# A change to a kernel

A Trainium2 kernel in Tile for eight cores. Each change is traced through the code before it is run; then its result is given, and at the end why.

## The inputs

From the reference program:

~~~python
D_MODEL = 1024
BATCH = 1
SEQ = 512
DEPTH = 2
MLA_HEADS = 8
MLA_NOPE = 64
MLA_ROPE = 32
MLA_V = 64
Q_LORA = 384
KV_LORA = 256
ROPE_BASE = 10000.0
DSA_HEADS = 8
DSA_DIM = 64
IDX_HEADS = 8
IDX_DIM = 32
TOPK_MAX = 256
D_MIX = MLA_HEADS * MLA_V + DSA_HEADS * DSA_DIM
N_EXPERTS = 16
N_GROUPS = 4
EXPERTS_PER_GROUP = N_EXPERTS // N_GROUPS
TOP_K_EXPERTS = 2
GROUP_SCORE_K = 2
D_FF_EXPERT = 512
ALPHA = (2.0 * DEPTH) ** 0.25
BETA = (8.0 * DEPTH) ** -0.25
Q_BLOCK = 128
LN_EPS = 1e-5
RMS_EPS = 1e-6
SPLIT_SIZES = (Q_LORA, KV_LORA, MLA_ROPE, DSA_HEADS * DSA_DIM, DSA_DIM, DSA_DIM,
               IDX_HEADS * IDX_DIM, IDX_DIM, IDX_HEADS)
SPLIT_POINTS = tuple(int(v) for v in np.cumsum(SPLIT_SIZES)[:-1])
IN_COLS = int(sum(SPLIT_SIZES))
DSA_V_START = int(sum(SPLIT_SIZES[:5]))
kernel_name = 'hybrid_mla_dsa_grouped_moe_deepnorm'
_drawn_inputs = setup_float32
def setup_float32(seed: int = 0) -> dict:
    key = jax.random.key(0)
    ks = jax.random.split(key, 20)
    f32 = jnp.float32
    nrm = lambda k, shape, s: jax.random.normal(k, shape, f32) * s
    col_scale = np.ones((IN_COLS,), np.float32)
    col_scale[DSA_V_START:DSA_V_START + DSA_DIM] = BETA
    w_in = nrm(ks[1], (DEPTH, D_MODEL, IN_COLS), D_MODEL ** -0.5) * jnp.asarray(col_scale)
    return {
        'x': jax.random.normal(ks[0], (BATCH, SEQ, D_MODEL), f32),
        'w_in': w_in,
        'q_norm_g': 1.0 + nrm(ks[2], (DEPTH, Q_LORA), 0.02),
        'w_q_up': nrm(ks[3], (DEPTH, Q_LORA, MLA_HEADS * (MLA_NOPE + MLA_ROPE)), Q_LORA ** -0.5),
        'kv_norm_g': 1.0 + nrm(ks[4], (DEPTH, KV_LORA), 0.02),
        'w_uk': nrm(ks[5], (DEPTH, KV_LORA, MLA_HEADS * MLA_NOPE), KV_LORA ** -0.5),
        'w_uv': nrm(ks[6], (DEPTH, KV_LORA, MLA_HEADS * MLA_V), BETA * KV_LORA ** -0.5),
        'w_o': nrm(ks[7], (DEPTH, D_MIX, D_MODEL), BETA * D_MIX ** -0.5),
        'ln1_g': 1.0 + nrm(ks[8], (DEPTH, D_MODEL), 0.02),
        'ln1_b': nrm(ks[9], (DEPTH, D_MODEL), 0.02),
        'router_w': nrm(ks[10], (D_MODEL, N_EXPERTS), D_MODEL ** -0.5),
        'router_bias': nrm(ks[11], (N_EXPERTS,), 0.01),
        'w_gate': nrm(ks[12], (DEPTH, N_EXPERTS, D_MODEL, D_FF_EXPERT), BETA * D_MODEL ** -0.5),
        'w_up': nrm(ks[13], (DEPTH, N_EXPERTS, D_MODEL, D_FF_EXPERT), BETA * D_MODEL ** -0.5),
        'w_down': nrm(ks[14], (DEPTH, N_EXPERTS, D_FF_EXPERT, D_MODEL), BETA * D_FF_EXPERT ** -0.5),
        'ln2_g': 1.0 + nrm(ks[15], (DEPTH, D_MODEL), 0.02),
        'ln2_b': nrm(ks[16], (DEPTH, D_MODEL), 0.02),
    }
def setup_float32(seed=0):
    import zlib
    import numpy as np
    out = dict(_drawn_inputs(seed))
    spreads = {}
    factors = {'q_norm_g': 8.0, 'kv_norm_g': 8.0, 'router_bias': 3.895}
    for name, (base, spread) in spreads.items():
        noise = np.random.default_rng([zlib.crc32(name.encode()), seed]).standard_normal(out[name].shape)
        drawn = base * np.exp(spread * noise) if base else spread * noise
        out[name] = __import__('jax').numpy.asarray(drawn.astype(out[name].dtype))
    for name, factor in factors.items():
        out[name] = (out[name] * factor).astype(out[name].dtype)
    return out
def setup_inputs():
    return {k: jnp.asarray(v).astype(jnp.bfloat16) for k, v in setup_float32(0).items()}
~~~

## The kernel

This version passes the check below. Parts that the changes do not touch are left out, as marked.

~~~python
import numpy as np
import ml_dtypes
import concourse.bass as bass
from concourse import mybir
BF = mybir.dt.bfloat16
F16 = mybir.dt.float16
F32 = mybir.dt.float32
AF = mybir.ActivationFunctionType
OP = mybir.AluOpType
AX = mybir.AxisListType
HAND = {mybir.EngineType.PE, mybir.EngineType.DVE, mybir.EngineType.Activation}
GROUPS = [list(range(8))]
DEPTH = 2
ALPHA = (2.0 * DEPTH) ** 0.25
NEG = -1.0e30
SLOTS = (0, 128, 256, 384)
CORES = ("core_a", "core_b", "hbm")
def input_shard_spec():
    return {
        "w_gate": (None, CORES, None, None),
        "w_up": (None, CORES, None, None),
        "w_down": (None, CORES, None, None),
    }
def _consts():
# ... lines 25 to 33 left out
    for r in range(8):
# ... lines 35 to 37 left out
        C = np.concatenate([c, c], 0)
        S = np.concatenate([-s, s], 0)
# ... lines 40 to 70 left out
    p2 = np.zeros((128, 256), np.float32)
# ... lines 72 to 75 left out
def kernel(tc, ins, outs):
# ... lines 77 to 79 left out
    cf_d = nc.inline_tensor(cf_np, name="c_f32")
    cb_d = nc.inline_tensor(cb_np, name="c_bf")
    cp_d = nc.inline_tensor(cp_np, name="c_pay")
    cg_d = nc.inline_tensor(cg_np, name="c_g")
    p2_d = nc.inline_tensor(p2_np, name="c_p2")
    pid = nc.sync.partition_id()
    ds = bass.ds
    V, A, G, PE = nc.vector, nc.scalar, nc.gpsimd, nc.tensor
    with tc.sbuf_pool(name="cst", bufs=1) as cst, tc.sbuf_pool(name="wts", bufs=1) as wp, \
# ... lines 89 to 92 left out
        def T(shape, dtype, name, pool=ap, bufs=1):
            tag = share.get(name, name)
            if tag not in full:
                return pool.tile(shape, dtype, name=name, tag=tag, bufs=bufs)
            fs, fd = full[tag]
            t = pool.tile(fs, fd, name=name, tag=tag, bufs=bufs)
            n = int(np.prod(shape[1:]))
            v = t[0:shape[0], :]
            if fd != dtype:
                v = v.bitcast(dtype)
            v = v[:, 0:n]
            if len(shape) == 3:
                v = v.rearrange("p (a b) -> p a b", a=shape[1])
            elif len(shape) == 4:
                v = v.rearrange("p (a b c) -> p a b c", a=shape[1], b=shape[2])
            return v
        turn = [0]
        def B(i):
            return pp.tile([128, 512], F32, name="bank%d" % i, tag="bank%d" % i, bufs=1)
        def P(name=None, dtype=F32, bufs=2):
            if name is None:
                turn[0] = (turn[0] + 1) % 5
                return B(turn[0])
            return pp.tile([128, 512 if dtype == F32 else 1024], dtype, name=name, tag=name, bufs=bufs)
        xb = T([128, 512], BF, "xb")
        xv = ins["x"][0].rearrange("(j r) f -> j (r f)", r=8)
        for hh in range(2):
            nc.sync.dma_start(out=xb[64 * hh:64 * hh + 64, :], in_=xv[:, ds(pid * 1024 + 512 * hh, 512)])
        cg = T([128, 2112], F16, "cg", cst)
        nc.scalar.dma_start(out=cg[:, 0:128], in_=cg_d[:, 0:128])
        cf = T([128, 384], F32, "cf", cst)
        nc.sync.dma_start(out=cf[:], in_=cf_d[ds(pid * 128, 128), :])
        cb = T([128, 128], BF, "cb", cst)
        nc.sync.dma_start(out=cb[64:128, :], in_=cb_d[ds(pid * 64, 64), :])
        pay = T([128, 64], F16, "pay", cst)
        payk = T([128, 320], F16, "payk", cst)
        nc.sync.dma_start(out=pay[:, 0:64], in_=cp_d[ds(pid * 128, 128), 0:64])
        V.memset(payk[:, 256:320], 0.0)
        p2 = T([128, 256], F32, "p2", cst)
        nc.sync.dma_start(out=p2[:], in_=p2_d[:, :])
        nc.scalar.dma_start(out=cg[:, 128:2112], in_=cg_d[:, 128:2112])
        ident = cg[:, 0:128]
        identb = T([128, 128], BF, "identb", cst)
        V.tensor_copy(identb[:], ident)
        onehot = cg[:, 128:640]
        triu = cg[:, 1152:1280]
        ones16 = cg[:, 1280:1408]
        iota1 = cg[:, 1408:1536]
        ident2 = cg[:, 1536:1600]
        pair = p2[:, 0:128]
        ones32 = p2[:, 128:256]
        eps = T([128, 2], F32, "eps", cst)
        V.memset(eps[:, 0:1], 1e-5)
        V.memset(eps[:, 1:2], 1e-6)
        vpay = T([64, 320], F16, "vpay", cst)
        V.memset(vpay[:], 1.0)
        dqT = T([128, 512], F16, "dqT", cst)
        V.tensor_copy(dqT[:], cg[:, 640:1152])
        W = {}
        WCH = ((1184, 1608), (384, 672), (0, 384), (672, 1184))
        def gate(dst, dep):
            if dep is not None:
                for _ in range(len(dst.shape) - 2):
                    dep = dep.unsqueeze(1)
                G.tensor_copy(dst, dep.broadcast_to(list(dst.shape)))
        def load_gq(l):
            gq = T([128, 5], BF, "gq", wp, 2)
            nc.sync.dma_start(out=gq[:, 0:3], in_=ins["q_norm_g"][l].rearrange("(k p) -> p k", p=128))
            nc.sync.dma_start(out=gq[:, 3:5], in_=ins["kv_norm_g"][l].rearrange("(k p) -> p k", p=128))
            W.setdefault(l, {})["gq"] = gq
        def load_ln(l, dep):
            lnp = T([128, 4, 512], BF, "lnp", wp, 2)
            gate(lnp[0:1, :, 0:1], dep)
            gate(lnp[64:65, :, 0:1], dep)
            for i, nm in enumerate(("ln1_g", "ln1_b", "ln2_g", "ln2_b")):
                for hh in range(2):
                    nc.sync.dma_start(out=lnp[64 * hh:64 * hh + 64, i, :],
                                      in_=ins[nm][l, 512 * hh:512 * hh + 512].partition_broadcast(64))
            W[l]["lnp"] = lnp
        def load_win(l, dep, chunks):
            w = W.setdefault(l, {})
            wi = ins["w_in"][l].rearrange("(k p) c -> p k c", p=128)
            if 0 in chunks:
                w["win"] = T([128, 8, 1608], BF, "win", wp)
            for ch in chunks:
                a, b = WCH[ch]
                gate(w["win"][0:1, 0:8:4, a:a + 1], dep)
                for k in range(0, 8, 4):
                    nc.sync.dma_start(out=w["win"][:, k:k + 4, a:b], in_=wi[:, k:k + 4, a:b])
        def load_mat(l, nm, key, shape, dep):
            t = T(shape, BF, nm, wp)
            gate(t[0:1, 0, 0:1], dep)
            nc.sync.dma_start(out=t[:], in_=ins[key][l].rearrange("(k p) c -> p k c", p=128))
            W[l][nm] = t
        def load_wo(l, dep):
            wo = T([128, 8, 1024], BF, "wo", wp)
            wov = ins["w_o"][l].rearrange("(k p) c -> p k c", p=128)
            gate(wo[0:1, 0:8:2, 0:1], dep)
            for k in range(4):
                nc.sync.dma_start(out=wo[:, 2 * k:2 * k + 2, :], in_=wov[:, 2 * k:2 * k + 2, :])
            W[l]["wo"] = wo
        def load_moe(l, dep):
            wg = T([128, 2, 8, 512], BF, "wg", wp)
            wu = T([128, 2, 8, 512], BF, "wu", wp)
            wd = T([128, 2, 4, 1024], BF, "wd", wp)
            gate(wg[0:1, :, 0:8:4, 0:1], dep)
            gate(wu[0:1, :, 0:8:4, 0:1], dep)
            gate(wd[0:1, :, 0:4:2, 0:1], dep)
            for e in range(2):
                for kk in range(2):
                    sl = slice(4 * kk, 4 * kk + 4)
                    nc.sync.dma_start(out=wg[:, e, sl, :], in_=ins["w_gate"][l, e].rearrange("(k p) c -> p k c", p=128)[:, sl, :])
                    nc.sync.dma_start(out=wu[:, e, sl, :], in_=ins["w_up"][l, e].rearrange("(k p) c -> p k c", p=128)[:, sl, :])
                for kk in range(2):
                    sl = slice(2 * kk, 2 * kk + 2)
                    nc.sync.dma_start(out=wd[:, e, sl, :], in_=ins["w_down"][l, e].rearrange("(k p) c -> p k c", p=128)[:, sl, :])
            W[l].update(wg=wg, wu=wu, wd=wd)
        rw = T([128, 8, 16], BF, "rw", cst)
        rb = T([64, 16], BF, "rb", cst)
        load_gq(0)
        load_win(0, None, (0, 2))
        def transpose4(src, dtype):
            ps = P("t", dtype, 2)
            for b in range(4):
                PE.transpose(ps[:, 128 * b:128 * b + 128], src[:, 128 * b:128 * b + 128],
                             identb[:] if dtype == BF else ident)
            xt = T([128, 4, 128], dtype, "xT%s" % ("b" if dtype == BF else "h"), bufs=2)
            V.tensor_copy(xt[:].rearrange("p b c -> p (b c)"), ps[:, 0:512])
            return xt
        def xk(xt, k):
            return xt[:, k % 4, 64 * (k // 4):64 * (k // 4) + 64]
        LNEXP = "natural_log_exp_and_others"
        A.preload_act_table_set(LNEXP)
        def rstd_from(ps_ap, n, name):
            r = T([128, 64], F32, name + "_r")
            A.activation(r[:], ps_ap, AF.Ln, bias=eps[:, 1:2], scale=1.0 / n)
            A.activation(r[:], r[:], AF.Exp, scale=-0.5)
            return r
        def add_resid(ps, resid, start, stop):
            for i in range(2):
                PE.matmul(ps, cg[:, 1856 + 128 * i:1984 + 128 * i], resid, start=(start and i == 0), stop=(stop and i == 1),
                          skip_group_check=True)
        def layernorm(z, w, which, odt=F16):
            st = T([128, 6], F32, "st")
# ... lines 237 to 253 left out
        def ahq(t_ap):
            return t_ap.rearrange("p (a h q) -> p h a q", a=4, h=8)
        def hj(t_ap, nh=8):
            return t_ap.rearrange("p (h a q) -> p h a q", h=nh, a=4)
        def keyview(KT, p0, p1, off, c0, c1):
            b = off // 64
            return KT[p0:p1, 4 * b + c0:4 * b + c1].rearrange("p c R q -> p (c R q)")
# ... lines 261 to 279 left out
        def attention(l, xt, resid):
# ... lines 281 to 283 left out
            G.tensor_copy(gq[:], w["gq"][:])
            pdk = B(0)
            for k in range(8):
                PE.matmul(pdk[0:64, 0:64], win[:, k, 1184:1248], xk(xt, k), start=(k == 0), stop=(k == 7))
            for k in range(8):
                PE.matmul(pdk[64:96, 0:64], win[:, k, 1568:1600], xk(xt, k), start=(k == 0), stop=(k == 7))
            A.activation(pay[0:96, 0:64], pdk[0:96, 0:64], AF.Copy)
            KD = T([128, 4, 8, 16], F16, "KD")
            with tc.collective(replica_groups=GROUPS, shared_outs=[KD[:]], sems=1) as cc:
                inc = cc.remote_dma_broadcast_einops(KD[:], pay[:].rearrange("p (x q) -> p x q", q=16), remote_sem=cc.sems[0],
                                                     repeat="R p x q -> S p x R q")
                cc.wait_inc(cc.sems[0], inc, acquire=[KD[:]])
            after_k(l, KD)
            pik = B(1)
            for k in range(8):
                PE.matmul(pik[0:64, 0:64], xk(xt, k), win[:, k, 1248:1312], start=(k == 0), stop=(k == 7))
            for k in range(8):
                PE.matmul(pik[0:64, 64:72], xk(xt, k), win[:, k, 1600:1608], start=(k == 0), stop=(k == 7))
            piq = B(2)
            for m in range(2):
                for k in range(8):
                    PE.matmul(piq[:, 64 * m:64 * m + 64], win[:, k, 1312 + 128 * m:1440 + 128 * m], xk(xt, k),
                              start=(k == 0), stop=(k == 7))
            iwc = T([128, 4], F32, "iwc")
            iwv = pik[0:64, 64:72].rearrange("p (g two) -> p two g", two=2)
            V.tensor_copy(iwc[0:64, :], iwv[:, 0, :])
            V.tensor_copy(iwc[64:128, :], iwv[:, 1, :])
            iqT = T([128, 8, 64], F16, "iqT")
            iqv = iqT[64:96].rearrange("p (m h) j -> p m h j", m=2)
            for h4 in range(4):
                src = piq[32 * h4:32 * h4 + 32, 0:128].rearrange("p (m j) -> p m j", m=2)
                if h4 >= 2:
                    A.activation(iqv[:, :, h4, :], src, AF.Copy)
                else:
                    V.tensor_copy(iqv[:, :, h4, :], src)
            A.activation(vpay[:, 256:320], pik[0:64, 0:64], AF.Copy)
            wsel = T([128, 4, 64], F16, "wsel")
            for g in range(4):
                G.tensor_scalar(wsel[:, g, :], ident2, iwc[:, g:g + 1], None, op0=OP.mult)
            rel = T([128, 4, 512], F16, "rel")
            for g in range(4):
                pd = B((3, 4, 5, 0)[g])
                PE.matmul(pd[:], iqT[64:96, 2 * g:2 * g + 2, :], keyview(KD, 64, 96, 0, 0, 4), start=True, stop=True)
                if g % 2:
                    A.activation(rel[:, g, :], pd[:], AF.Relu)
                else:
                    V.tensor_scalar(rel[:, g, :], pd[:], 0.0, None, op0=OP.max)
            pqa = B(1)
            for m in range(3):
                for k in range(8):
                    PE.matmul(pqa[:, 64 * m:64 * m + 64], win[:, k, 128 * m:128 * m + 128], xk(xt, k),
                              start=(k == 0), stop=(k == 7))
            sqq = T([128, 192], F32, "sqq")
            A.activation(sqq[:], pqa[:, 0:192], AF.Square)
            psc = B(2)
            for hf in range(2):
                for g in range(4):
                    PE.matmul(psc[64 * hf:64 * hf + 64, 0:256], wsel[:, g, :],
                              rel[:, g].rearrange("p (c R q) -> p c R q", c=4, R=8)[:, :, 4 * hf:4 * hf + 4, :],
                              start=(g == 0), stop=(g == 3))
            sc0 = T([128, 256], F32, "sc0")
            V.tensor_tensor(sc0[:], psc[:, 0:256], cf[:, 128:384], op=OP.add)
            lst = T([128, 129], F32, "lst")
            G.memset(lst[:, 0:1], 3.0e38)
            def rounds():
                cur = sc0
                for i in range(16):
                    V.max(lst[:, 1 + 8 * i:9 + 8 * i], cur[:])
                    if i < 15:
                        nxt = T([128, 256], F32, "scw%d" % (i % 2))
                        V.match_replace(nxt[:], lst[:, 1 + 8 * i:9 + 8 * i], cur[:], -3.0e38)
                        cur = nxt
                    yield
            rit = rounds()
            def adv(n):
                for _ in range(n):
                    next(rit, None)
            pss = P("t", F32, 2)
            for m2 in range(3):
                PE.matmul(pss[:, 0:64], ones32, sqq[:, 64 * m2:64 * m2 + 64], start=(m2 == 0), stop=(m2 == 2))
            rq = rstd_from(pss[:, 0:64], 384, "rq")
            krsw = T([128, 8, 32], BF, "krsw", wp)
            G.tensor_copy(krsw[:, :, 0:16], w["win"][:, :, 656:672])
            G.tensor_copy(krsw[:, :, 16:32], w["win"][:, :, 640:656])
            pkv = B(3)
            for t in range(2):
                for k in range(8):
                    PE.matmul(pkv[:, 64 * t:64 * t + 64], win[:, k, 384 + 128 * t:512 + 128 * t], xk(xt, k),
                              start=(k == 0), stop=(k == 7))
            sq = T([128, 128], F32, "sqk")
            A.activation(sq[:], pkv[:, 0:128], AF.Square)
            pkr = B(4)
            for k in range(8):
                PE.matmul(pkr[64:96, 0:64], win[:, k, 640:672], xk(xt, k), start=(k == 0), stop=(k == 7))
            for k in range(8):
                PE.matmul(pkr[96:128, 0:64], krsw[:, k, :], xk(xt, k), start=(k == 0), stop=(k == 7))
            pss2 = P("t", F32, 2)
            for t in range(2):
                PE.matmul(pss2[:, 0:64], ones32, sq[:, 64 * t:64 * t + 64], start=(t == 0), stop=(t == 1))
            kr = T([128, 64], F32, "kr")
            V.tensor_tensor(kr[64:128, :], pkr[64:128, 0:64], cf[64:128, 0:64], op=OP.mult)
            adv(1)
            q32 = T([128, 192], F32, "q32")
            for m in range(3):
                V.scalar_tensor_tensor(q32[:, 64 * m:64 * m + 64], pqa[:, 64 * m:64 * m + 64], gq[:, m:m + 1], rq[:],
                                       op0=OP.mult, op1=OP.mult)
            qn = T([128, 2, 192], F16, "qn")
            A.activation(qn[:, 0, :], q32[:], AF.Copy)
            rk = rstd_from(pss2[:, 0:64], 256, "rk")
            adv(1)
            V.tensor_tensor(qn[:, 1, :], q32[:], qn[:, 0, :], op=OP.subtract)
            adv(1)
            if l == 0:
                prep_weights(0)
            pqu = B(0)
            for h in range(8):
                for s in range(2):
                    for m in range(3):
                        PE.matmul(pqu[:, 64 * h:64 * h + 64], w["wq8"][:, m, h, :], qn[:, s, 64 * m:64 * m + 64],
                                  start=(s == 0 and m == 0), stop=(s == 1 and m == 2))
            for d in (64, 96):
                V.tensor_tensor(payk[d:d + 32, 256:320], kr[64:96, :], kr[96:128, :], op=OP.add)
            c32 = T([128, 128], F32, "c32")
            for t in range(2):
                V.scalar_tensor_tensor(c32[:, 64 * t:64 * t + 64], pkv[:, 64 * t:64 * t + 64], gq[:, 3 + t:4 + t], rk[:],
                                       op0=OP.mult, op1=OP.mult)
            A.activation(payk[:, 0:128], c32[:], AF.Copy)
            adv(1)
            V.tensor_tensor(payk[:, 128:256], c32[:], payk[:, 0:128], op=OP.subtract)
            KT = T([128, 20, 8, 16], F16, "KT")
            with tc.collective(replica_groups=GROUPS, shared_outs=[KT[:]], sems=1) as cc:
                inc = 0
                pv3 = payk[:].rearrange("p (x q) -> p x q", q=16)
                for xs in (slice(0, 10), slice(10, 20)):
                    inc += cc.remote_dma_broadcast_einops(KT[:, xs], pv3[:, xs], remote_sem=cc.sems[0],
                                                          repeat="R p x q -> S p x R q")
                cc.wait_inc(cc.sems[0], inc, acquire=[KT[:]])
            adv(2)
            qno = T([128, 512], F16, "qno")
            A.activation(qno[0:64, :], pqu[0:64, :], AF.Copy)
            V.tensor_tensor(qno[64:128, :], pqu[0:64, :], qno[0:64, :], op=OP.subtract)
            adv(1)
            ql = T([128, 2, 2, 512], F16, "ql")
            pql = [B(1), B(2)]
            for t in range(2):
                for h in range(8):
                    PE.matmul(pql[t][:].rearrange("p (a h q) -> p h a q", a=4, h=8)[:, h],
                              w["wukT"][:, h // 2, h % 2, 128 * t:128 * t + 128],
                              qno[:, 64 * h:64 * h + 64].rearrange("p (a q) -> p a q", a=4), start=True, stop=True)
            pt = P("t", F16, 2)
            for t in range(2):
                PE.transpose(pt[0:64, 128 * t:128 * t + 128], payk[:, 64 * t:64 * t + 64], ident)
            A.activation(vpay[:, 0:256], pt[0:64, 0:256], AF.Copy)
            VN = T([128, 4, 320], F16, "VN")
            with tc.collective(replica_groups=GROUPS, shared_outs=[VN[:]], sems=1) as cc:
                inc = cc.remote_dma_broadcast_einops(VN[:], vpay[:], remote_sem=cc.sems[0],
                                                     repeat="R (c q) f -> S (R q) c f", sizes={"q": 16})
                cc.wait_inc(cc.sems[0], inc, acquire=[VN[:]])
            after_kv(l, VN)
            qrT = T([128, 512], F16, "qrT")
            V.tensor_tensor(ahq(qrT[64:128, :]), hj(pqu[64:128, :]),
                            cf[64:128, 64:128].rearrange("p (a q) -> p a q", a=4).unsqueeze(1).broadcast_to([64, 8, 4, 16]),
                            op=OP.mult)
            for t in range(2):
                A.activation(ql[:, 0, t, :], pql[t][:], AF.Copy, scale=float(96.0 ** -0.5))
            for t in range(2):
                V.scalar_tensor_tensor(ql[:, 1, t, :], pql[t][:], float(96.0 ** -0.5), ql[:, 0, t, :], op0=OP.mult, op1=OP.subtract)
                adv(1)
            probs = T([128, 8, 512], F16, "probs")
            def softmax(name, lg):
                nm = T([128, 4], F32, name + "nm")
                den = T([128, 4], F32, name + "den")
                prob, dg, pt, pT = [None] * 4, [None] * 4, [None] * 4, [None] * 4
                def red(a):
                    n = 128 * (a + 1)
                    V.tensor_reduce(nm[:, a:a + 1], lg[a][:, 0:n], axis=AX.X, op=OP.max, negate=True)
                    prob[a] = probs[:, a + 4 * (name == "d"), :]
                    A.activation(prob[a][:, 0:n], lg[a][:, 0:n], AF.Exp, bias=nm[:, a:a + 1], accum_out=den[:, a:a + 1])
                def norm(a):
                    V.reciprocal(den[:, a:a + 1], den[:, a:a + 1])
                    dg[a] = T([128, 128], F16, "diag", bufs=4)
                    V.tensor_scalar(dg[a][:], ident, den[:, a:a + 1], None, op0=OP.mult)
                def flip(a):
                    pt[a] = P("t", F32, 2)
                    for c in range(a + 1):
                        PE.matmul(pt[a][:, 128 * c:128 * c + 128], prob[a][:, 128 * c:128 * c + 128], dg[a][:], start=True, stop=True)
                def move(a, on):
                    pT[a] = T([128, 4, 128], F16, "pT", bufs=4)
                    n = 128 * (a + 1)
                    v = pT[a][:, 0:a + 1].rearrange("p c x -> p (c x)")
                    for e, f, g in {"a": [(A, 0, n)], "v": [(V, 0, n)], "b": [(A, 0, n // 2), (V, n // 2, n)]}[on]:
                        if e is A:
                            A.activation(v[:, f:g], pt[a][:, f:g], AF.Copy)
                        else:
                            V.tensor_copy(v[:, f:g], pt[a][:, f:g])
                return red, norm, flip, move, pT
            def s_mla(a, ps):
                n = 128 * (a + 1)
                cols = slice(128 * a, 128 * a + 128)
                first = True
                for (ko, s) in ((0, 0), (128, 0), (0, 1)):
                    for t in range(2):
                        PE.matmul(ps[:, 0:n], ql[:, s, t, cols], keyview(KT, 0, 128, ko + 64 * t, 0, a + 1), start=first, stop=False)
                        first = False
                PE.matmul(ps[:, 0:n], qrT[64:128, cols], keyview(KT, 64, 128, 256, 0, a + 1), start=False, stop=False)
                PE.matmul(ps[:, 128 * a:n], onehot[64:128, cols], cb[64:128, :], start=False, stop=True)
            po = []
            def pv_mla(a):
                cols = slice(128 * a, 128 * a + 128)
                for t in range(2):
                    for c in range(a + 1):
                        PE.matmul(po[t][:, cols], VN[:, c, 128 * t:128 * t + 128], mT[a][:, c, :], start=(c == 0), stop=(c == a))
            def s_dsa(a):
                n = 128 * (a + 1)
                PE.matmul(dlg[a][:, 0:n], dqT[0:98, 128 * a:n], keyview(KD, 0, 98, 0, 0, a + 1), start=True, stop=False,
                          skip_group_check=True)
            def mask(a):
                n = 128 * (a + 1)
                PE.matmul(dlg[a][:, 0:n], onehot[0:64, 128 * a:n], mb[:, 0:n], start=False, stop=True, skip_group_check=True)
            def pv_dsa(a):
                for c in range(a + 1):
                    PE.matmul(pod[0:64, 128 * a:128 * a + 128], VN[:, c, 256:320], dT[a][:, c, :], start=(c == 0), stop=(c == a))
            mlg = [B(3), B(4)]
            dlg = []
# ... lines 508 to 510 left out
            s_mla(1, mlg[1])
            adv(1)
            mred(0)
            pdq = P("t", F32, 2)
            for m in range(4):
                for k in range(8):
                    PE.matmul(pdq[:, 64 * m:64 * m + 64], win[:, k, 672 + 128 * m:800 + 128 * m], xk(xt, k),
                              start=(k == 0), stop=(k == 7))
            adv(2)
            mred(1)
            mnorm(0)
            mlg.append(B(3))
            s_mla(2, mlg[2])
            for par in range(2):
                dst = ahq(dqT[0:64, :]).rearrange("p (m two) a q -> p two m a q", two=2)[:, par]
                A.activation(dst, hj(pdq[64 * par:64 * par + 64, 0:256], 4), AF.Copy, scale=0.125)
            adv(1)
            mnorm(1)
            mlg.append(B(4))
            s_mla(3, mlg[3])
# ... lines 531 to 537 left out
            s_dsa(1)
            adv(2)
            mred(2)
            pv_mla(0)
            pv_mla(1)
            adv(1)
            mnorm(2)
            dlg.append(B(3))
# ... lines 546 to 605 left out
            def wo_part(bs, last):
                for b in bs:
                    for hh in range(2):
                        PE.matmul(pmix[64 * hh:64 * hh + 64, :], mixT[:, b, :], w["wo"][:, b, 512 * hh:512 * hh + 512],
                                  start=False, stop=(b == last), skip_group_check=True)
# ... lines 611 to 622 left out
        def moe(l, x2):
# ... lines 624 to 626 left out
            with tc.collective(replica_groups=GROUPS, shared_outs=[xall[:]], sems=2) as cc:
                inc = 0
                for hh in range(2):
                    inc += cc.remote_dma_broadcast_einops(xall[:, :, 512 * hh:512 * hh + 512], x16[64 * hh:64 * hh + 64, :],
                                                          remote_sem=cc.sems[0], repeat="R (c q) f -> S (R q) c f",
                                                          sizes={"q": 16})
                cc.wait_inc(cc.sems[0], inc, acquire=[xall[:]])
            if l + 1 < DEPTH:
                dep = xall[0:1, 0, 0:1]
# ... lines 636 to 646 left out
            def R(shape, name):
                return T([64] + shape, F32, "r_" + name)
# ... lines 649 to 681 left out
            with tc.collective(replica_groups=GROUPS, shared_outs=[gall[:]], sems=1) as cc:
                inc = cc.remote_dma_broadcast_einops(gall[:], gate[:], remote_sem=cc.sems[0],
                                                     rearrange="R (c q) (S e) -> S (R q) c e", sizes={"q": 16, "e": 2})
                cc.wait_inc(cc.sems[0], inc, acquire=[gall[:]])
            sl = T([128, 4, 2], F16, "sl")
            ts(sl[:], gall[:], 0.0, None, op0=OP.is_gt)
# ... lines 688 to 699 left out
            def expert_pass(slot0, more):
# ... lines 701 to 705 left out
                S = T([128, 4, 2, 128], F16, "S")
# ... lines 707 to 766 left out
                for hh in range(2):
                    for c in range(4):
# ... lines 769 to 776 left out
                        else:
                            V.tensor_copy(dst, pq[:])
            expert_pass(SLOTS[0], False)
            most = nc.values_load(cnti[0:1, 0:1], min_val=0, max_val=512)
            with tc.If(most > 128):
                for slot0 in SLOTS[1:]:
                    expert_pass(slot0, True)
            recv = T([128, 8, 512], F16, "recv")
            with tc.collective(replica_groups=GROUPS, shared_outs=[recv[:]], sems=1) as cc:
                inc = 0
                for hh in range(2):
                    inc += cc.remote_dma_broadcast_einops(recv[64 * hh:64 * hh + 64], part[:, :, 512 * hh:512 * hh + 512],
                                                          remote_sem=cc.sems[0], rearrange="R (S q) c f -> S (c q) R f",
                                                          sizes={"q": 16})
                cc.wait_inc(cc.sems[0], inc, acquire=[recv[:]])
            if l + 1 < DEPTH:
                prep_weights(l + 1)
            pf = B(5)
            add_resid(pf[:], x2[:], True, False)
            for r in range(8):
                PE.matmul(pf[:], ident, recv[:, r, :], start=False, stop=(r == 7), skip_group_check=True)
            return layernorm(pf[:], w, 1, F16 if l + 1 < DEPTH else BF)
        def after_k(l, KD):
            if l == 0:
                dep = KD[0:1, 0, 0, 0:1]
                load_win(0, dep, (1,))
                load_mat(0, "wqn", "w_q_up", [128, 3, 768], dep)
                load_mat(0, "wuk", "w_uk", [128, 2, 512], dep)
        def after_kv(l, VN):
            dep = VN[0:1, 0, 0:1]
            if l == 0:
                load_win(0, dep, (3,))
                load_mat(0, "wuv", "w_uv", [128, 2, 512], dep)
                load_ln(0, dep)
                nc.sync.dma_start(out=rw[:], in_=ins["router_w"].rearrange("(k p) e -> p k e", p=128))
                nc.sync.dma_start(out=rb[:], in_=ins["router_bias"][:].partition_broadcast(64))
                load_wo(0, dep)
            load_moe(l, dep)
        with tc.manual_schedule(engines=HAND):
            xt = transpose4(xb, BF)
            resid = xb[:]
            for l in range(DEPTH):
                x2 = attention(l, xt, resid)
                x3 = moe(l, x2)
                if l + 1 < DEPTH:
                    xt = transpose4(x3, F16)
                    resid = x3[:]
        xo = x3
        fin = T([128, 2, 8, 512], BF, "wu", wp)
        fin = fin[0:64].rearrange("p e k f -> p (e k f)").rearrange("p (r f) -> p r f", r=8)
        with tc.collective(replica_groups=GROUPS, shared_outs=[fin[:]], sems=1) as cc:
            inc = 0
            for hh in range(2):
                inc += cc.remote_dma_broadcast_einops(fin[:, :, 512 * hh:512 * hh + 512], xo[64 * hh:64 * hh + 64, :],
                                                      remote_sem=cc.sems[0], repeat="R p f -> S p R f")
            cc.wait_inc(cc.sems[0], inc, acquire=[fin[:]])
        nc.sync.dma_start(out=out[0].rearrange("(j r) f -> j r f", r=8), in_=fin[:])
~~~

## The check

Each version is built for the chip and then run in the instruction-level simulator with its race detector on. The run must end, and the outputs must be finite and agree with the reference within bounds. A version can fail by a data race, a semaphore race, a deadlock, NaN or inf, wrong values, a read of memory that it has not written, or a refusal by the build. The simulator fills memory that was never written with NaN and refuses most reads of bytes that still belong to an earlier tile. Tile gives a tile its slot at its first write; tiles of one tag take their slots in the order in which the code first writes them, while other ready work may be reordered; a deadlock over slots is found when the kernel is built.

## Change 1, to the kernel above

~~~diff
--- before.py
+++ after.py
@@ -114,24 +114,26 @@
                 turn[0] = (turn[0] + 1) % 5
                 return B(turn[0])
             return pp.tile([128, 512 if dtype == F32 else 1024], dtype, name=name, tag=name, bufs=bufs)
+        W = {}
+        WCH = ((1184, 1608), (384, 672), (0, 384), (672, 1184))
+        cg = T([128, 2112], F16, "cg", cst)
+        ident = cg[:, 0:128]
+        nc.scalar.dma_start(out=ident, in_=cg_d[:, 0:128])
+        W[0] = {"win": T([128, 8, 1608], BF, "win", wp)}
+        for k in range(0, 8, 4):
+            nc.scalar.dma_start(out=W[0]["win"][:, k:k + 4, 1184:1608],
+                                in_=ins["w_in"][0].rearrange("(k p) c -> p k c", p=128)[:, k:k + 4, 1184:1608])
         xb = T([128, 512], BF, "xb")
         xv = ins["x"][0].rearrange("(j r) f -> j (r f)", r=8)
         for hh in range(2):
             nc.sync.dma_start(out=xb[64 * hh:64 * hh + 64, :], in_=xv[:, ds(pid * 1024 + 512 * hh, 512)])
-        cg = T([128, 2112], F16, "cg", cst)
-        nc.scalar.dma_start(out=cg[:, 0:128], in_=cg_d[:, 0:128])
-        cf = T([128, 384], F32, "cf", cst)
-        nc.sync.dma_start(out=cf[:], in_=cf_d[ds(pid * 128, 128), :])
-        cb = T([128, 128], BF, "cb", cst)
-        nc.sync.dma_start(out=cb[64:128, :], in_=cb_d[ds(pid * 64, 64), :])
         pay = T([128, 64], F16, "pay", cst)
         payk = T([128, 320], F16, "payk", cst)
         nc.sync.dma_start(out=pay[:, 0:64], in_=cp_d[ds(pid * 128, 128), 0:64])
+        cf = T([128, 384], F32, "cf", cst)
+        cb = T([128, 128], BF, "cb", cst)
+        p2 = T([128, 256], F32, "p2", cst)
         V.memset(payk[:, 256:320], 0.0)
-        p2 = T([128, 256], F32, "p2", cst)
-        nc.sync.dma_start(out=p2[:], in_=p2_d[:, :])
-        nc.scalar.dma_start(out=cg[:, 128:2112], in_=cg_d[:, 128:2112])
-        ident = cg[:, 0:128]
         identb = T([128, 128], BF, "identb", cst)
         V.tensor_copy(identb[:], ident)
         onehot = cg[:, 128:640]
@@ -147,9 +149,6 @@
         vpay = T([64, 320], F16, "vpay", cst)
         V.memset(vpay[:], 1.0)
         dqT = T([128, 512], F16, "dqT", cst)
-        V.tensor_copy(dqT[:], cg[:, 640:1152])
-        W = {}
-        WCH = ((1184, 1608), (384, 672), (0, 384), (672, 1184))
         def gate(dst, dep):
             if dep is not None:
                 for _ in range(len(dst.shape) - 2):
@@ -172,7 +171,7 @@
         def load_win(l, dep, chunks):
             w = W.setdefault(l, {})
             wi = ins["w_in"][l].rearrange("(k p) c -> p k c", p=128)
-            if 0 in chunks:
+            if "win" not in w:
                 w["win"] = T([128, 8, 1608], BF, "win", wp)
             for ch in chunks:
                 a, b = WCH[ch]
@@ -210,7 +209,10 @@
         rw = T([128, 8, 16], BF, "rw", cst)
         rb = T([64, 16], BF, "rb", cst)
         load_gq(0)
-        load_win(0, None, (0, 2))
+        load_win(0, None, (1,))
+        nc.sync.dma_start(out=cg[:, 1536:1600], in_=cg_d[:, 1536:1600])
+        nc.sync.dma_start(out=p2[:], in_=p2_d[:, :])
+        nc.sync.dma_start(out=cf[:], in_=cf_d[ds(pid * 128, 128), :])
         def transpose4(src, dtype):
             ps = P("t", dtype, 2)
             for b in range(4):
@@ -308,41 +310,63 @@
             iwv = pik[0:64, 64:72].rearrange("p (g two) -> p two g", two=2)
             V.tensor_copy(iwc[0:64, :], iwv[:, 0, :])
             V.tensor_copy(iwc[64:128, :], iwv[:, 1, :])
-            iqT = T([128, 8, 64], F16, "iqT")
-            iqv = iqT[64:96].rearrange("p (m h) j -> p m h j", m=2)
+            wsel = T([128, 4, 64], F16, "wsel")
+            for g in range(4):
+                V.tensor_scalar(wsel[:, g, :], ident2, iwc[:, g:g + 1], None, op0=OP.mult)
+            iqT = [T([128, 2, 2, 64], F16, "iqT%d" % i) for i in range(2)]
             for h4 in range(4):
                 src = piq[32 * h4:32 * h4 + 32, 0:128].rearrange("p (m j) -> p m j", m=2)
+                dst = iqT[h4 // 2][64:96, :, h4 % 2, :]
                 if h4 >= 2:
-                    A.activation(iqv[:, :, h4, :], src, AF.Copy)
+                    A.activation(dst, src, AF.Copy)
                 else:
-                    V.tensor_copy(iqv[:, :, h4, :], src)
+                    V.tensor_copy(dst, src)
             A.activation(vpay[:, 256:320], pik[0:64, 0:64], AF.Copy)
-            wsel = T([128, 4, 64], F16, "wsel")
-            for g in range(4):
-                G.tensor_scalar(wsel[:, g, :], ident2, iwc[:, g:g + 1], None, op0=OP.mult)
+            krsw = T([128, 8, 32], BF, "krsw", wp)
+            G.tensor_copy(krsw[:, :, 0:16], w["win"][:, :, 656:672])
+            G.tensor_copy(krsw[:, :, 16:32], w["win"][:, :, 640:656])
+            pkv = B(3)
+            for t in range(2):
+                for k in range(8):
+                    PE.matmul(pkv[:, 64 * t:64 * t + 64], win[:, k, 384 + 128 * t:512 + 128 * t], xk(xt, k),
+                              start=(k == 0), stop=(k == 7))
+            sq = T([128, 128], F32, "sqk")
+            A.activation(sq[:], pkv[:, 0:128], AF.Square)
             rel = T([128, 4, 512], F16, "rel")
             for g in range(4):
-                pd = B((3, 4, 5, 0)[g])
-                PE.matmul(pd[:], iqT[64:96, 2 * g:2 * g + 2, :], keyview(KD, 64, 96, 0, 0, 4), start=True, stop=True)
+                pd = B((4, 5, 0, 1)[g])
+                PE.matmul(pd[:], iqT[g % 2][64:96, g // 2], keyview(KD, 64, 96, 0, 0, 4), start=True, stop=True)
                 if g % 2:
                     A.activation(rel[:, g, :], pd[:], AF.Relu)
                 else:
                     V.tensor_scalar(rel[:, g, :], pd[:], 0.0, None, op0=OP.max)
-            pqa = B(1)
-            for m in range(3):
-                for k in range(8):
-                    PE.matmul(pqa[:, 64 * m:64 * m + 64], win[:, k, 128 * m:128 * m + 128], xk(xt, k),
-                              start=(k == 0), stop=(k == 7))
-            sqq = T([128, 192], F32, "sqq")
-            A.activation(sqq[:], pqa[:, 0:192], AF.Square)
+            pss2 = P("t", F32, 2)
+            for t in range(2):
+                PE.matmul(pss2[:, 0:64], ones32, sq[:, 64 * t:64 * t + 64], start=(t == 0), stop=(t == 1))
+            rk = rstd_from(pss2[:, 0:64], 256, "rk")
+            pkr = P("t", F32, 2)
+            for k in range(8):
+                PE.matmul(pkr[64:96, 0:64], win[:, k, 640:672], xk(xt, k), start=(k == 0), stop=(k == 7))
+            for k in range(8):
+                PE.matmul(pkr[96:128, 0:64], krsw[:, k, :], xk(xt, k), start=(k == 0), stop=(k == 7))
             psc = B(2)
             for hf in range(2):
                 for g in range(4):
                     PE.matmul(psc[64 * hf:64 * hf + 64, 0:256], wsel[:, g, :],
                               rel[:, g].rearrange("p (c R q) -> p c R q", c=4, R=8)[:, :, 4 * hf:4 * hf + 4, :],
                               start=(g == 0), stop=(g == 3))
+            c32 = T([128, 128], F32, "c32")
+            for t in range(2):
+                V.scalar_tensor_tensor(c32[:, 64 * t:64 * t + 64], pkv[:, 64 * t:64 * t + 64], gq[:, 3 + t:4 + t], rk[:],
+                                       op0=OP.mult, op1=OP.mult)
+            A.activation(payk[:, 0:128], c32[:], AF.Copy)
+            kr = T([128, 64], F32, "kr")
+            V.tensor_tensor(kr[64:128, :], pkr[64:128, 0:64], cf[64:128, 0:64], op=OP.mult)
+            for d in (64, 96):
+                V.tensor_tensor(payk[d:d + 32, 256:320], kr[64:96, :], kr[96:128, :], op=OP.add)
             sc0 = T([128, 256], F32, "sc0")
             V.tensor_tensor(sc0[:], psc[:, 0:256], cf[:, 128:384], op=OP.add)
+            V.tensor_tensor(payk[:, 128:256], c32[:], payk[:, 0:128], op=OP.subtract)
             lst = T([128, 129], F32, "lst")
             G.memset(lst[:, 0:1], 3.0e38)
             def rounds():
@@ -358,38 +382,41 @@
             def adv(n):
                 for _ in range(n):
                     next(rit, None)
+            KT = T([128, 20, 8, 16], F16, "KT")
+            with tc.collective(replica_groups=GROUPS, shared_outs=[KT[:]], sems=1) as cc:
+                inc = 0
+                pv3 = payk[:].rearrange("p (x q) -> p x q", q=16)
+                for xs in (slice(0, 10), slice(10, 20)):
+                    inc += cc.remote_dma_broadcast_einops(KT[:, xs], pv3[:, xs], remote_sem=cc.sems[0],
+                                                          repeat="R p x q -> S p x R q")
+                cc.wait_inc(cc.sems[0], inc, acquire=[KT[:]])
+            pqa = B(4)
+            for m in range(3):
+                for k in range(8):
+                    PE.matmul(pqa[:, 64 * m:64 * m + 64], win[:, k, 128 * m:128 * m + 128], xk(xt, k),
+                              start=(k == 0), stop=(k == 7))
+            sqq = T([128, 192], F32, "sqq")
+            A.activation(sqq[:], pqa[:, 0:192], AF.Square)
+            pt = P("t", F16, 2)
+            for t in range(2):
+                PE.transpose(pt[0:64, 128 * t:128 * t + 128], payk[:, 64 * t:64 * t + 64], ident)
             pss = P("t", F32, 2)
             for m2 in range(3):
                 PE.matmul(pss[:, 0:64], ones32, sqq[:, 64 * m2:64 * m2 + 64], start=(m2 == 0), stop=(m2 == 2))
+            A.activation(vpay[:, 0:256], pt[0:64, 0:256], AF.Copy)
             rq = rstd_from(pss[:, 0:64], 384, "rq")
-            krsw = T([128, 8, 32], BF, "krsw", wp)
-            G.tensor_copy(krsw[:, :, 0:16], w["win"][:, :, 656:672])
-            G.tensor_copy(krsw[:, :, 16:32], w["win"][:, :, 640:656])
-            pkv = B(3)
-            for t in range(2):
-                for k in range(8):
-                    PE.matmul(pkv[:, 64 * t:64 * t + 64], win[:, k, 384 + 128 * t:512 + 128 * t], xk(xt, k),
-                              start=(k == 0), stop=(k == 7))
-            sq = T([128, 128], F32, "sqk")
-            A.activation(sq[:], pkv[:, 0:128], AF.Square)
-            pkr = B(4)
-            for k in range(8):
-                PE.matmul(pkr[64:96, 0:64], win[:, k, 640:672], xk(xt, k), start=(k == 0), stop=(k == 7))
-            for k in range(8):
-                PE.matmul(pkr[96:128, 0:64], krsw[:, k, :], xk(xt, k), start=(k == 0), stop=(k == 7))
-            pss2 = P("t", F32, 2)
-            for t in range(2):
-                PE.matmul(pss2[:, 0:64], ones32, sq[:, 64 * t:64 * t + 64], start=(t == 0), stop=(t == 1))
-            kr = T([128, 64], F32, "kr")
-            V.tensor_tensor(kr[64:128, :], pkr[64:128, 0:64], cf[64:128, 0:64], op=OP.mult)
-            adv(1)
+            VN = T([128, 4, 320], F16, "VN")
+            with tc.collective(replica_groups=GROUPS, shared_outs=[VN[:]], sems=1) as cc:
+                inc = cc.remote_dma_broadcast_einops(VN[:], vpay[:], remote_sem=cc.sems[0],
+                                                     repeat="R (c q) f -> S (R q) c f", sizes={"q": 16})
+                cc.wait_inc(cc.sems[0], inc, acquire=[VN[:]])
+            adv(2)
             q32 = T([128, 192], F32, "q32")
             for m in range(3):
                 V.scalar_tensor_tensor(q32[:, 64 * m:64 * m + 64], pqa[:, 64 * m:64 * m + 64], gq[:, m:m + 1], rq[:],
                                        op0=OP.mult, op1=OP.mult)
             qn = T([128, 2, 192], F16, "qn")
             A.activation(qn[:, 0, :], q32[:], AF.Copy)
-            rk = rstd_from(pss2[:, 0:64], 256, "rk")
             adv(1)
             V.tensor_tensor(qn[:, 1, :], q32[:], qn[:, 0, :], op=OP.subtract)
             adv(1)
@@ -401,45 +428,20 @@
                     for m in range(3):
                         PE.matmul(pqu[:, 64 * h:64 * h + 64], w["wq8"][:, m, h, :], qn[:, s, 64 * m:64 * m + 64],
                                   start=(s == 0 and m == 0), stop=(s == 1 and m == 2))
-            for d in (64, 96):
-                V.tensor_tensor(payk[d:d + 32, 256:320], kr[64:96, :], kr[96:128, :], op=OP.add)
-            c32 = T([128, 128], F32, "c32")
-            for t in range(2):
-                V.scalar_tensor_tensor(c32[:, 64 * t:64 * t + 64], pkv[:, 64 * t:64 * t + 64], gq[:, 3 + t:4 + t], rk[:],
-                                       op0=OP.mult, op1=OP.mult)
-            A.activation(payk[:, 0:128], c32[:], AF.Copy)
-            adv(1)
-            V.tensor_tensor(payk[:, 128:256], c32[:], payk[:, 0:128], op=OP.subtract)
-            KT = T([128, 20, 8, 16], F16, "KT")
-            with tc.collective(replica_groups=GROUPS, shared_outs=[KT[:]], sems=1) as cc:
-                inc = 0
-                pv3 = payk[:].rearrange("p (x q) -> p x q", q=16)
-                for xs in (slice(0, 10), slice(10, 20)):
-                    inc += cc.remote_dma_broadcast_einops(KT[:, xs], pv3[:, xs], remote_sem=cc.sems[0],
-                                                          repeat="R p x q -> S p x R q")
-                cc.wait_inc(cc.sems[0], inc, acquire=[KT[:]])
+            after_kv(l, VN)
             adv(2)
             qno = T([128, 512], F16, "qno")
             A.activation(qno[0:64, :], pqu[0:64, :], AF.Copy)
+            adv(1)
             V.tensor_tensor(qno[64:128, :], pqu[0:64, :], qno[0:64, :], op=OP.subtract)
             adv(1)
             ql = T([128, 2, 2, 512], F16, "ql")
-            pql = [B(1), B(2)]
+            pql = [B(1), B(5)]
             for t in range(2):
                 for h in range(8):
                     PE.matmul(pql[t][:].rearrange("p (a h q) -> p h a q", a=4, h=8)[:, h],
                               w["wukT"][:, h // 2, h % 2, 128 * t:128 * t + 128],
                               qno[:, 64 * h:64 * h + 64].rearrange("p (a q) -> p a q", a=4), start=True, stop=True)
-            pt = P("t", F16, 2)
-            for t in range(2):
-                PE.transpose(pt[0:64, 128 * t:128 * t + 128], payk[:, 64 * t:64 * t + 64], ident)
-            A.activation(vpay[:, 0:256], pt[0:64, 0:256], AF.Copy)
-            VN = T([128, 4, 320], F16, "VN")
-            with tc.collective(replica_groups=GROUPS, shared_outs=[VN[:]], sems=1) as cc:
-                inc = cc.remote_dma_broadcast_einops(VN[:], vpay[:], remote_sem=cc.sems[0],
-                                                     repeat="R (c q) f -> S (R q) c f", sizes={"q": 16})
-                cc.wait_inc(cc.sems[0], inc, acquire=[VN[:]])
-            after_kv(l, VN)
             qrT = T([128, 512], F16, "qrT")
             V.tensor_tensor(ahq(qrT[64:128, :]), hj(pqu[64:128, :]),
                             cf[64:128, 64:128].rearrange("p (a q) -> p a q", a=4).unsqueeze(1).broadcast_to([64, 8, 4, 16]),
@@ -799,13 +801,20 @@
         def after_k(l, KD):
             if l == 0:
                 dep = KD[0:1, 0, 0, 0:1]
-                load_win(0, dep, (1,))
+                load_win(0, dep, (2,))
                 load_mat(0, "wqn", "w_q_up", [128, 3, 768], dep)
                 load_mat(0, "wuk", "w_uk", [128, 2, 512], dep)
         def after_kv(l, VN):
             dep = VN[0:1, 0, 0:1]
             if l == 0:
+                gate(cg[0:1, 128:129], dep)
+                gate(cg[0:1, 1600:1601], dep)
+                nc.sync.dma_start(out=cg[:, 128:1536], in_=cg_d[:, 128:1536])
+                V.tensor_copy(dqT[96:98, :], cg[96:98, 640:1152])
+                gate(cb[64:65, 0:1], dep)
+                nc.sync.dma_start(out=cb[64:128, :], in_=cb_d[ds(pid * 64, 64), :])
                 load_win(0, dep, (3,))
+                nc.sync.dma_start(out=cg[:, 1600:2112], in_=cg_d[:, 1600:2112])
                 load_mat(0, "wuv", "w_uv", [128, 2, 512], dep)
                 load_ln(0, dep)
                 nc.sync.dma_start(out=rw[:], in_=ins["router_w"].rearrange("(k p) e -> p k e", p=128))
~~~

### Trace

1. The diff, in order.
   - Head: `W`, `WCH` and `cg` move up. `ident` (cg columns 0:128) and win columns 1184:1608 load on the scalar queue. The loads of `cf`, `cb`, `p2` and cg 128:2112 leave this place.
   - `dqT` (tag dqT, [128, 512] F16): the full copy from `cg[:, 640:1152]` is removed.
   - `load_win`: the tile is made on `"win" not in w`. The startup call loads chunk 1, then cg 1536:1600, `p2` and `cf`.
   - Attention, first part: `wsel` moves from gpsimd to vector; `iqT` becomes two tiles; krsw and pkv (bank 3) come earlier; the `pd` banks become 4, 5, 0, 1; pss2 and pkr use tag "t"; c32, kr and the payk writes come earlier.
   - Attention, second part: the KT collective, pqa (bank 4), pt, pss and the VN collective come earlier; `after_kv` now follows pqu; pql uses banks 1 and 5.
   - `after_k` loads chunk 2. `after_kv` loads cg 128:1536, then dqT rows 96:98, cb and cg 1600:2112.

2. Does win still get its bytes? For l = 0, `W[0]` holds "win" at once and columns 1184:1608 are loaded into it. `load_gq` uses `setdefault`, so the dict survives. Chunk 1 (384:672) loads into the same tile at startup, chunk 2 (0:384) in `after_k`, chunk 3 (672:1184) in `after_kv`. First uses: pdk, pik and piq read 1184:1608; krsw, pkv and pkr read 384:672; pqa reads 0:384 after `after_k`; pdq reads 672:1184 after `after_kv`. Each range has its writer before its reader.

3. Does splitting `iqT` keep the heads? The old tile held head 4m + h4, and g took heads 2g and 2g+1. For g = 0 the new operand is `iqT[0][64:96, 0]`, h4 = 0, 1 of m = 0: heads 0, 1. For g = 1 it is `iqT[1][64:96, 0]`: heads 2, 3. For g = 3 it is `iqT[1][64:96, 1]`: heads 6, 7. All agree, and rows 64:96 are written by the four copies.

4. `wsel` on vector: `ident2` is cg 1536:1600, loaded at startup by its own DMA. `iwc` is written by the two vector copies just above. Both inputs are SBUF from partition 0, and the scalar is F32, so the operands are legal.

5. Do the bank tiles cycle? pdk (bank 0) ends at the pay copy, before pd g = 2. pik (bank 1) ends at the iwc copies and the vpay copy, issued before pd g = 3. piq (bank 2) ends with the iqT copies, before psc. pd g = 0 (bank 4) ends with rel, before pqa. pkv (bank 3) ends with c32, before `mlg` takes B(3). pqa ends with q32, before `mlg` takes B(4). pql on bank 5 follows pd g = 1, whose rel is consumed by psc. No printed tile waits on a later instruction.

6. Tag "t", two slots, order pss2, pkr, pt, pss. pt needs pss2's slot, freed by the Ln of `rk` on scalar. That Ln needs pss2, fed by `sq` and ones32. On scalar, `sqq` precedes the vpay copy, and the tensor queue computes pqa before the pt transposes. No circular wait.

7. payk sources: columns 0:128 by the scalar copy of c32, 128:256 by the subtraction, 256:320 rows 64:128 by the kr sums and rows 0:64 by the memset. All stand before the KT collective. `cf` is loaded before kr. vpay columns 256:320 are written from pik and 0:256 from pt, before the VN collective.

8. Late constants: cg 128:1536, cb and cg 1600:2112 now wait on VN through `gate`. `onehot` and cb are printed in `s_mla`, which follows `after_kv`, and `add_resid` (1856:2112) follows too where its calls are printed. `prep_weights` is left out and runs at l = 0 before these loads; whether it uses cg beyond `ident` is not judged.

9. The removed `V.tensor_copy(dqT[:], cg[:, 640:1152])` wrote all 128 partitions. Who writes dqT now? `V.tensor_copy(dqT[96:98, :], cg[96:98, 640:1152])` writes partitions 96 and 97. The per-layer copies write `ahq(dqT[0:64, :])`, for par = 0 and par = 1: partitions 0 to 63 only. Partitions 64 to 95 have no printed writer. The tile is made in `cst`, and the diff shows `def gate` right after its creation, so no memset was put there.

10. Are those 32 partitions read? `s_dsa` multiplies `dqT[0:98, 128 * a:n]` with `keyview(KD, 0, 98, 0, 0, a + 1)`. For a = 1 the stationary operand is rows 0 to 97, columns 128:256, so rows 64 to 95 enter the contraction. The KD rows opposite them are the index keys, pay[64:96] copied from pdk rows 64:96, which are finite and generally nonzero. The old dqT rows came from the constant and kept these products defined. Could a zero on the KD side hide it? No, and NaN times any value stays NaN anyway.

11. Could the bytes be supplied by another name? The old code filled them through the removed copy alone among printed lines. The cg DMA of 128:1536 writes cg, not dqT. The unprinted stretches of `attention` are untouched by the change, so no new fill is placed there. The fault does not depend on timing: every schedule reads 32 × 128 F16 elements of dqT never written, 8 KiB for each a.

12. Weighing: the win chunks, the iqT split, banks and collectives close. The certain fault is `s_dsa` in layer 0 reading dqT partitions 64:96, which only the removed copy initialised. The unwritten read is met first; NaN in the logits would be its consequence. The forecast is a failure by a read of never-written memory.

Verdict before the run: it reads memory that it has not written, or goes out of bounds (chance of passing: 4 in 100).

### Result

The version read memory that it had not written, or went out of bounds.

~~~text
concourse.bass_interp.WorkerFailure: Worker process crashed during simulation: 1 (exit code 1), 2 (exit code 1), 3 (exit code 1), 4 (exit code 1), 5 (exit code 1), 6 (exit code 1), 7 (exit code 1), 8 (exit code 1)
Worker 1 raised RuntimeError: Attempt to read data for sbuf tensor dqT_130 (id: 17) accessed memory that's partially uninitialized
(The other workers' errors are in this exception's `raised`, and on stderr.)
~~~

## Trying a fix

Steps 9 to 11 found this fault: the message's dqT_130 is dqT, whose partitions 64:96 lost their writer before `s_dsa` reads rows 0:98. As long as `s_dsa` reads rows 0:98, a repair must supply zeros there, because KD rows 64:96 hold index keys that must add nothing; one startup memset serves both layers.

~~~diff
--- before.py
+++ after.py
@@ -150,4 +150,5 @@
         V.memset(vpay[:], 1.0)
         dqT = T([128, 512], F16, "dqT", cst)
+        V.memset(dqT[64:96, :], 0.0)
         def gate(dst, dep):
             if dep is not None:
~~~

Rows 0:64 come from the activations, 64:96 from the memset and 96:98 from the late constant, so each row that `s_dsa` reads has a writer in both layers. The memset adds no tile. The left-out constant rows were likely zero, since the index keys do not belong in these logits. A later race or a late constant that left-out code reads early could have been hidden by the stop; that keeps the chance below certainty. Chance of passing: 84 in 100.

The patched version passed the check.

The run confirms that zeros in rows 64:96 satisfy the read check and keep the outputs within bounds; no chip run was made. That the left-out constant holds zeros there was a guess: agreement within bounds supports it but does not show those bytes. This cures the fault, adds no wait on the late loads and gives up no part of the change. No other printed place calls for the same repair.

## Why change 1 failed

Every partition of a matmul operand enters the contraction, so each needs a defined value. This follows from `lhsT.T @ rhs` on the Trainium skill's TensorE page and from the stated check. Before the change, the full copy at startup protected the gap. On a chip (not run) leftover SBUF bytes there would be multiplied by the index keys and added to the DSA logits, so wrong values are to be expected.

The trace in hindsight. The predicted kind of failure was right. Steps 9 and 10 decided it. The message does not name the instruction; the `s_dsa` matmul is the likely reader, being the only printed read of `dqT`.

False, step 1: `pqa` and `pss` do not come earlier. The old code placed `pqa` before `psc` and `pss` before `pkv`; the new code places both after the `KT` collective. The verdict did not rest on this.

Step 11 could not see whether a left-out line already filled those rows; the run shows that none did before the read. Step 8 left `prep_weights` open; the patched version keeps the late loads and passed, so the simulator found no fault there.

To carry over. When a full-tile initialising copy is narrowed to a few partitions, add up the partitions of all remaining writers and compare them with the partition range of each operand that reads the tile.
